# A change to a kernel

A Trainium2 kernel in Tile for eight cores. Each change is traced through the code before it is run; then its result is given, and at the end why.

## The inputs

From the reference program:

~~~python
D_MODEL = 2048
BATCH = 1
SEQ = 256
DEPTH = 2
CHUNK = 64
N_META = 16
N_MIXERS = 2
N_S5_LAYERS = (DEPTH + 1) // 2
N_ATT_LAYERS = DEPTH // 2
EPS = 1e-6
S5_WIDTH = D_MODEL // 2
S5_GROUP = 16
S5_GROUPS = S5_WIDTH // S5_GROUP
S5_STATE = 64
DT_MIN = 1e-3
DT_MAX = 1e-1
HEAD_DIM = 64
N_HEADS = D_MODEL // HEAD_DIM
N_KV = N_HEADS // 8
GQA = N_HEADS // N_KV
Q_WIDTH = N_HEADS * HEAD_DIM
KV_WIDTH = N_KV * HEAD_DIM
WINDOW = 128
WINDOW_CHUNKS = WINDOW // CHUNK
REL_BUCKETS = 32
REL_MAX_DIST = 128
D_FF = 4 * D_MODEL
kernel_name = "hybrid_s5_swa_sink_streaming_trunk"
~~~

The reference program's inputs, by name, type and shape, before any split over the cores:

~~~text
x: bfloat16 [1, 256, 2048]
meta_tokens: bfloat16 [16, 2048]
norm_mix_gain: bfloat16 [2, 2048]
norm_mlp_gain: bfloat16 [2, 2048]
s5_w_in: bfloat16 [1, 2048, 1024]
s5_log_dt: bfloat16 [1, 64]
s5_a_re: bfloat16 [1, 64, 64]
s5_a_im: bfloat16 [1, 64, 64]
s5_b_re: bfloat16 [1, 64, 64, 16]
s5_b_im: bfloat16 [1, 64, 64, 16]
s5_c_re: bfloat16 [1, 64, 16, 64]
s5_c_im: bfloat16 [1, 64, 16, 64]
s5_d: bfloat16 [1, 1024]
s5_w_glu: bfloat16 [1, 1024, 1024]
s5_b_glu: bfloat16 [1, 1024]
s5_w_out: bfloat16 [1, 1024, 2048]
attn_w_qkv: bfloat16 [1, 2048, 2560]
attn_q_gain: bfloat16 [1, 64]
attn_k_gain: bfloat16 [1, 64]
attn_sinks: bfloat16 [1, 32]
attn_w_o: bfloat16 [1, 2048, 2048]
rel_bias_table: bfloat16 [32, 32]
mlp_w1: bfloat16 [2, 2048, 8192]
mlp_w2: bfloat16 [2, 8192, 2048]
~~~

## The kernel

This version passes the check below. Parts that the changes do not touch are left out, as marked.

~~~python
import math
import numpy as np
import concourse.bass as bass
from concourse import mybir
BF = mybir.dt.bfloat16
F16 = mybir.dt.float16
F32 = mybir.dt.float32
ACT = mybir.ActivationFunctionType
ALU = mybir.AluOpType
AX = mybir.AxisListType
ALL = ("core_a", "core_b", "hbm")
GROUPS = [list(range(8))]
EPS = 1e-6
S0 = 2.0 ** -4
S1 = 2.0 ** -6
S2 = 2.0 ** -6
MASK = -1.0e30
W = 512
RUNS = [(-280, -91, 15), (-90, -64, 14), (-63, -46, 13), (-45, -32, 12), (-31, -23, 11), (-22, -16, 10), (-15, -12, 9),
        (-11, -8, 8), (-7, -7, 7), (-6, -6, 6), (-5, -5, 5), (-4, -4, 4), (-3, -3, 3), (-2, -2, 2), (-1, -1, 1), (0, 0, 0),
        (1, 1, 17), (2, 2, 18), (3, 3, 19), (4, 4, 20), (5, 5, 21), (6, 6, 22), (7, 7, 23), (8, 11, 24), (12, 15, 25),
        (16, 22, 26), (23, 31, 27), (32, 45, 28), (46, 63, 29), (64, 90, 30), (91, 231, 31)]
# ... lines 23 to 43 left out
def kernel(tc, ins, outs):
    nc = tc.nc
    out = outs[0]
    SYNC = mybir.DependencyInfo(mybir.DependencyClass.Sync, mybir.DependencyReason.DATA)
# ... lines 48 to 52 left out
    HALF = [dict(i=0, off=0, n=144, m0=16), dict(i=1, off=144, n=128, m0=0)]
    from contextlib import ExitStack
    es = ExitStack()
    with es:
        P = es.enter_context(tc.sbuf_pool(name="persist", bufs=1))
        PSM = es.enter_context(tc.psum_pool(name="psm", bufs=3))
        PSA = es.enter_context(tc.psum_pool(name="psa", bufs=5))
        def mm(shape, dt=F32, name="mm"):
            return PSM.tile(shape, dt, tag="mm", name=name)
        def pa(shape, dt=F32, name="pa"):
            return PSA.tile(shape, dt, tag="pa", name=name)
        Ar = [P.tile([128, 4, 8 * 2 * h["n"]], F16, name=f"Ar{h['i']}") for h in HALF]
# ... lines 65 to 68 left out
        EX = [4, 2]
        H1r = [P.tile([128, 8, 2 * h["n"] + EX[h["i"]]], F16, name=f"H1r{h['i']}") for h in HALF]
        H2r = [P.tile([128, 8, 2 * h["n"] + EX[h["i"]]], F16, name=f"H2r{h['i']}") for h in HALF]
        H3r = [H2r[i][:].rearrange("p r f -> p (r f)").bitcast(BF)[:, 0:8 * 258].rearrange("p (r f) -> p r f", r=8) for i in range(2)]
        Or = [H1r[i][:].rearrange("p r f -> p (r f)")[:, 0:2048].rearrange("p (r f) -> p r f", r=8) for i in range(2)]
        DP = es.enter_context(tc.tile_pool(name="dramp", bufs=1, space=bass.MemoryType.DRAM))
        OUTr = [H1r[i][:].rearrange("p r f -> p (r f)").bitcast(BF)[:, 0:2048].rearrange("p (r f) -> p r f", r=8) for i in range(2)]
        Tdr = DP.tile([4, W], BF, name="Tdr")
# ... lines 77 to 79 left out
        def bcast(dst, src, pat, rearr=False):
            s = cc.sems[sem_i[0]]
            sem_i[0] += 1
            inc = cc.remote_dma_broadcast_einops(dst, src, remote_sem=s, **({"rearrange": pat} if rearr else {"repeat": pat}))
            cc.wait_inc(s, inc, acquire=[dst])
        ident_b = P.tile([128, 128], BF, name="ident_b")
        ident_f = P.tile([128, 128], F32, name="ident_f")
        ident_h = P.tile([128, 128], F16, name="ident_h")
        ones_b = P.tile([128, 128], BF, name="ones_b")
        flip_b = P.tile([128, 128], BF, name="flip_b")
        ones_f = P.tile([128, 128], F32, name="ones_f")
        I32 = mybir.dt.int32
        tmp_rs = P.tile([128, 2, 8], F32, name="tmp_rs")
        def rsqrt_steps(y, x, shape, iters=2, tmp=None):
            p, n = shape
            t = (tmp if tmp is not None else tmp_rs[:, 0, :])[0:p, 0:n]
            out_ = [lambda: nc.vector.tensor_scalar(out=t.bitcast(I32), in0=x.bitcast(I32), scalar1=1, scalar2=None, op0=ALU.logical_shift_right),
                    lambda: nc.vector.tensor_scalar(out=y.bitcast(I32), in0=t.bitcast(I32), scalar1=-1.0, scalar2=float(0x5F3759DF), op0=ALU.mult, op1=ALU.add)]
            for _ in range(iters):
                out_ += [lambda: nc.vector.tensor_mul(t, y, y),
                         lambda: nc.vector.scalar_tensor_tensor(out=t, in0=t, scalar=-0.5, in1=x, op0=ALU.mult, op1=ALU.mult),
                         lambda: nc.vector.scalar_tensor_tensor(out=y, in0=t, scalar=1.5, in1=y, op0=ALU.add, op1=ALU.mult)]
            return out_
        def rsqrt(*a, **k):
            for f in rsqrt_steps(*a, **k):
                f()
        def weave(small, big):
            n = max(len(small), len(big))
            for q in range(n):
                for lst in (small, big):
                    for f in lst[q * len(lst) // n:(q + 1) * len(lst) // n]:
                        f()
        w1t = [P.tile([128, 16, 256], BF, name=f"w1_{j}") for j in range(4)]
        w2t = [P.tile([128, 16, 256], BF, name=f"w2_{j}") for j in range(4)]
        hT1 = P.tile([128, 2, 272], F32, name="hT1")
        hT2 = P.tile([128, 2, 272], F32, name="hT2")
        bias = P.tile([128, 4, 288], BF, name="bias")
        sink = P.tile([128, 4], F32, name="sink")
        nsink = P.tile([128, 4], F32, name="nsink")
        gml = P.tile([128, 2, 2], F32, name="gml")
        gmx = P.tile([128, 2], F32, name="gmx")
        qkg = P.tile([128, 1], F32, name="qkg")
# ... lines 122 to 124 left out
        def wload(dst, src, lag=4):
            ins_ = nc.sync.dma_start(out=dst, in_=src)
            if gate[0] is not None:
                tc.add_manual_dep(ins_.ins, gate[0].ins.name, SYNC, reason="gate")
            dma_log.append(ins_)
            if len(dma_log) > lag:
                tc.add_manual_dep(ins_.ins, dma_log[-lag - 1].ins.name, SYNC, reason="pace")
            return ins_
        SP5 = tc.sbuf_pool(name="s5pool", bufs=1)
        S = SP5.__enter__()
        V = nc.vector
        ET = mybir.EngineType
        MAN = {ET.PE, ET.DVE, ET.Activation, ET.Pool}
        ms_front = tc.manual_schedule(engines=MAN)
        ms_front.__enter__()
        MAGIC = 12582912.0
        TWO_PI = 6.283185
        NT = 145
        par_b = S.tile([128, 3, 4], BF, name="par_b")
        xm = S.tile([16, 2048], BF, name="xm", tag="tXM")
        xt = [S.tile([128, 2048], BF, name=f"xt{j}", tag=f"tX{j}") for j in range(2)]
        xm2 = S.tile([128, 256], BF, name="xm2")
        win_b = S.tile([128, 16, 128], BF, name="win_b", tag="tWB")
        gk = S.tile([128, 16], BF, name="gk")
        Bn = S.tile([128, 2, 4, 16], BF, name="Bn")
        cn = S.tile([128, 2, 2, 64], BF, name="cn")
        dcol = S.tile([128, 2], BF, name="dcol")
        xsl = [S.tile([128, 256], BF, name=f"xsl{j}") for j in range(2)]
        xsm = S.tile([16, 256], BF, name="xsm")
# ... lines 154 to 178 left out
        def load_mlp_w1(l, tiles, js, nq=2, lag=4):
            m = 16 // nq
            for t, j in zip(tiles, js):
                for q in range(nq):
                    wload(t[:, m * q:m * q + m, :], w1v[l][:, m * q:m * q + m, 256 * j:256 * j + 256], lag)
        def load_mlp_w2(l, tiles, js, nq=2, lag=4):
            m = 8 // nq
            for t, j in zip(tiles, js):
                tv = t[:].rearrange("p (r e) n -> p r e n", e=2)
                for q in range(nq):
                    for e in range(2):
                        wload(tv[:, m * q:m * q + m, e, :], w2v[l, j, :, m * q:m * q + m, e, :], lag)
        gtmp = P.tile([128, 6], BF, name="gtmp")
        qkt = P.tile([128, 2], BF, name="qkt")
        sinkb = P.tile([128, 4], BF, name="sinkb")
        tabb = S.tile([32, 4], BF, name="tabb")
        oneh = S.tile([32, W], BF, name="oneh")
        qkf = P.tile([128, 2], F32, name="qkf")
# ... lines 197 to 212 left out
        hpi = S.tile([128, 1], F32, name="hpi")
        V.memset(hpi[:], math.pi / 2.0)
        stx = S.tile([128, 3], F32, name="stx")
        rx = S.tile([128, 3], F32, name="rx")
        V.memset(stx[:, 2:3], 2048.0)
        nhalf = S.tile([128, 3], F32, name="nhalf")
        V.memset(nhalf[:], -0.5)
        junk = S.tile([128, 2048], BF, name="junk", tag="tsq")
        warm = S.tile([128, 2], F32, name="warm")
        nc.scalar.activation(out=warm[:, 0:1], in_=hpi[:], func=ACT.Exp)
        nc.gpsimd.memset(ident_f[:], 0.0)
        nc.gpsimd.affine_select(out=ident_f[:], in_=ident_f[:], compare_op=ALU.not_equal, fill=1.0, base=0, pattern=[[-1, 128]], channel_multiplier=1)
        nc.gpsimd.dma_start(out=gk[:], in_=ins["norm_mix_gain"][0].rearrange("(p k) -> p k", k=16))
        iot = S.tile([128, NT], F32, name="iot")
        nc.gpsimd.iota(iot[:], pattern=[[1, NT]], base=0, channel_multiplier=0, allow_small_or_imprecise_dtypes=True)
        Bd = S.tile([128, 2, 4 * 160], BF, name="Bd")
        nc.gpsimd.memset(Bd[:], 0.0)
        grp = S.tile([128, 16], F32, name="grp")
        nc.gpsimd.memset(grp[:], 1.0)
        nc.gpsimd.affine_select(out=grp[:], in_=grp[:], compare_op=ALU.is_ge, fill=0.0, base=0, pattern=[[-8, 16]], channel_multiplier=1)
        nc.gpsimd.affine_select(out=grp[:], in_=grp[:], compare_op=ALU.is_ge, fill=0.0, base=7, pattern=[[8, 16]], channel_multiplier=-1)
        V.tensor_copy(out=ident_b[:], in_=ident_f[:])
        V.tensor_copy(out=ident_h[:], in_=ident_f[:])
        wps = mm([128, 512], name="warm")
        for j in range(30):
            nc.tensor.matmul(wps[:, 0:128], lhsT=ones_b[:], rhs=ones_b[:], start=True, stop=True)
        G = nc.gpsimd
        gkf = S.tile([128, 16], F32, name="gkf")
        G.tensor_copy(out=gkf[:], in_=gk[:])
        xT, u16, gT, zT = {}, {}, {}, {}
        for h in HALF:
            xT[h["i"]] = S.tile([128, 16, h["n"]], BF, name=f"xT{h['i']}")
        def fill(n):
            fp = mm([128, 128], name="fill")
            for _ in range(n):
                nc.tensor.matmul(fp[:], lhsT=ones_b[:], rhs=ones_b[:], start=True, stop=True)
# ... lines 249 to 255 left out
            def copy():
                if eng:
                    nc.scalar.copy(out=dst, in_=tp[:])
                else:
                    V.tensor_copy(out=dst, in_=tp[:])
# ... lines 261 to 263 left out
        par = S.tile([128, 20, 4], F32, name="par")
        ARE, AIM, LDT, DT, LRE, LIM, MAG, TH, K_, FR, SN, CS, BRE, BIM, DEN, FRE, FIM, T1, T2, AB = [par[:, j, :] for j in range(20)]
        xx = S.tile([128, 4, NT], F32, name="xx", tag="txx")
        kk = S.tile([128, 4, NT], F32, name="kk", tag="tkk")
        ct = S.tile([128, 4, NT], F16, name="ct")
        st_ = S.tile([128, 4, NT], F16, name="st_")
        fch = [
            lambda: V.tensor_scalar(out=K_, in0=TH, scalar1=MAGIC, scalar2=MAGIC, op0=ALU.add, op1=ALU.subtract),
            lambda: V.tensor_mul(T1, ARE, ARE),
            lambda: V.tensor_sub(FR, TH, K_),
# ... lines 274 to 289 left out
        win = S.tile([128, 16, 128], F16, name="win")
        def gain_win(eng, k0, k1):
            eng.tensor_tensor(out=win[:, k0:k1, :], in0=win_b[:, k0:k1, :],
                              in1=gk[:, k0:k1].unsqueeze(2).to_broadcast([128, k1 - k0, 128]), op=ALU.mult)
        def gain_act(k):
            nc.scalar.activation(out=win[:, k, :], in_=win_b[:, k, :], func=ACT.Copy, scale=gkf[:, k:k + 1])
        mcol = S.tile([128, 1], F32, name="mcol")
        xmv = xm[:].rearrange("t (p k) -> t k p", k=16)
        transposes(0, 0, 0)
        transposes(0, 1, 0)
        V.tensor_copy(out=par[:, 0:3, :], in_=par_b[:])
        transposes(0, 2, 0)
        transposes(0, 3, 0)
        nc.scalar.activation(out=DT, in_=LDT, func=ACT.Exp)
        nc.scalar.activation(out=junk[:], in_=xt[0][:], func=ACT.Square, accum_out=stx[:, 0:1])
        tpm = mm([128, 16, 16], BF, name="xtm")
        for k in range(16):
# ... lines 307 to 309 left out
        V.tensor_scalar(out=TH, in0=LIM, scalar1=1.0 / (2.0 * math.pi), scalar2=None, op0=ALU.mult)
        nc.scalar.activation(out=MAG, in_=LRE, func=ACT.Exp)
        V.tensor_tensor(out=xx[:], in0=iot[:].unsqueeze(1).to_broadcast([128, 4, NT]), in1=TH.unsqueeze(2).to_broadcast([128, 4, NT]), op=ALU.mult)
        V.tensor_copy(out=xT[0][:, :, 0:16], in_=tpm[:])
        V.tensor_scalar(out=kk[:], in0=xx[:], scalar1=MAGIC, scalar2=MAGIC, op0=ALU.add, op1=ALU.subtract)
        for a in range(2):
            for ri in range(2):
                G.tensor_copy(out=Bd[64 * a:64 * a + 64, ri, :].rearrange("p (i q) -> p i q", q=160)[:, :, 16 * a:16 * a + 16], in_=Bn[64 * a:64 * a + 64, ri])
        CW = Ar[1][:, 2, 0:1920].rearrange("p (v f) -> p v f", v=3)
        dd = Ar[1][:, 3, 0:128].bitcast(BF)
        G.memset(CW, 0.0)
        BT = S.tile([128, 2, 4, 128], BF, name="BT")
# ... lines 322 to 328 left out
        for k in range(10, 12):
            gain_act(k)
        nc.scalar.activation(out=junk[:, 0:256], in_=xm2[:], func=ACT.Square, accum_out=mcol[:])
        gain_win(G, 0, 3)
        gain_win(G, 3, 6)
# ... lines 334 to 337 left out
        KORD = (6, 7, 8, 9, 0, 1, 2, 10, 11, 12, 13, 14, 15, 3, 4, 5)
        def proj(h, q0=0, q1=16):
            i, n, m0 = h["i"], h["n"], h["m0"]
            if q0 == 0:
                ups[i] = pa([128, n], name="ups")
            for q in range(q0, q1):
                k = KORD[q]
                nc.tensor.matmul(ups[i][:], lhsT=win[:, k, :], rhs=xT[i][:, k, :], start=q == 0, stop=q == 15)
# ... lines 346 to 349 left out
        V.tensor_copy(out=stx[0:16, 2:3], in_=mps[:])
        V.tensor_scalar(out=stx[:, 0:3:2], in0=stx[:, 0:3:2], scalar1=1.0 / 2048.0, scalar2=EPS, op0=ALU.mult, op1=ALU.add)
        G.tensor_tensor(out=rx[:, 0:3:2], in0=stx[:, 0:3:2], in1=nhalf[:, 0:3:2], op=ALU.pow)
        V.tensor_sub(xx[:], xx[:], kk[:])
        dgx = [S.tile([128, h["n"]], F32, name=f"dgx{h['i']}") for h in HALF]
        V.tensor_scalar(out=dgx[0][:, 16:144], in0=ident_f[:], scalar1=rx[:, 0:1], scalar2=None, op0=ALU.mult)
        V.tensor_scalar(out=dgx[0][0:16, 0:16], in0=ident_f[0:16, 0:16], scalar1=rx[0:16, 2:3], scalar2=None, op0=ALU.mult)
        V.tensor_scalar(out=kk[:].bitcast(I32), in0=xx[:].bitcast(I32), scalar1=0x7FFFFFFF, scalar2=None, op0=ALU.bitwise_and)
        for f in fch:
# ... lines 359 to 361 left out
        nc.scalar.activation(out=warm[:, 1:2], in_=hpi[:], func=ACT.Sin)
        nc.scalar.activation(out=ct[:], in_=kk[:], func=ACT.Sin, scale=-TWO_PI, bias=hpi[:])
        nc.scalar.activation(out=st_[:], in_=xx[:], func=ACT.Sin, scale=TWO_PI)
        nc.scalar.activation(out=SN, in_=FR, func=ACT.Sin, scale=TWO_PI)
        nc.scalar.activation(out=CS, in_=AB, func=ACT.Sin, scale=-TWO_PI, bias=hpi[:])
        G.memset(flip_b[:], 0.0)
        G.affine_select(out=flip_b[:], in_=flip_b[:], compare_op=ALU.not_equal, fill=1.0, base=-127, pattern=[[1, 128]], channel_multiplier=1)
        def bcast_rms(h):
            i, n, m0 = h["i"], h["n"], h["m0"]
            rps[i] = pa([128, n], name="rps")
            nc.tensor.matmul(rps[i][:, m0:n], lhsT=ones_f[:], rhs=dgx[i][:, m0:n], start=True, stop=True)
            if m0:
                nc.tensor.matmul(rps[i][:, 0:16], lhsT=ones_f[0:16, :], rhs=dgx[i][0:16, 0:16], start=True, stop=True, skip_group_check=True)
        def scale_u(h):
            i, n = h["i"], h["n"]
            rbc = S.tile([128, n], F32, name=f"rbc{i}")
            V.tensor_copy(out=rbc[:], in_=rps[i][:])
            u16[i] = Ar[1][:, 3, 128:256] if i else S.tile([128, n], F16, name="u0")[:]
            V.tensor_mul(u16[i], ups[i][:], rbc[:])
        b16, mt = {}, {}
        CT = [ct[:, :, 0:h["n"]] for h in HALF]
        ST = [st_[:, :, 0:h["n"]] for h in HALF]
        def drive(h, split):
            i, n = h["i"], h["n"]
            b16[i] = S.tile([128, 2, 4, n], F16, name=f"b16_{i}", tag="b16A" if i == 0 else "b16B")
            for ri in range(2):
                for j in range(2):
                    bps = pa([128, 2, n], name="bps")
                    for q in range(2):
                        nc.tensor.matmul(bps[:, q, :], lhsT=BT[:, ri, 2 * j + q, :], rhs=u16[i], start=True, stop=True)
                    if split and ri == 0:
                        V.tensor_copy(out=b16[i][:, ri, 2 * j:2 * j + 2, :], in_=bps[:])
                    else:
                        nc.scalar.copy(out=b16[i][:, ri, 2 * j:2 * j + 2, :], in_=bps[:])
# ... lines 396 to 400 left out
        mt[0] = S.tile([128, 4, 4, 144], F16, name="mt0", tag="tXM")
        mt[1] = S.tile([128, 4, 4, 128], F16, name="mt1")
        w16 = [S.tile([128, 2, 4, HALF[0]["n"]], F16, name="w16_0", tag="tX0"), None]
        pr = [S.tile([128, 4, 4, HALF[0]["n"]], F16, name="pr0", tag="tWB"), None]
# ... lines 405 to 413 left out
        Cc = S.tile([128, 2, 4, 16], F32, name="Cc")
# ... lines 415 to 420 left out
        df = S.tile([128, 2], F32, name="df")
        G.tensor_copy(out=df[:], in_=dcol[:])
        nc.scalar.activation(out=dd, in_=ident_f[:], func=ACT.Copy, scale=df[:, 0:1])
        fill(50)
        T4 = Ar[1][0:4, 3, 256:256 + W].bitcast(BF)
# ... lines 426 to 434 left out
        Cf = S.tile([128, 6, 4, 16], F32, name="Cf")
        fre_b = FRE.unsqueeze(2).to_broadcast([128, 4, 16])
        fim_b = FIM.unsqueeze(2).to_broadcast([128, 4, 16])
        bgl = P.tile([128, 1], F32, name="bgl")
# ... lines 439 to 444 left out
        for v_, (src, sg) in enumerate(((4, 1.0), (4, -1.0), (5, -1.0))):
            for a in range(2):
                dst = CW[64 * a:64 * a + 64, v_].rearrange("p (i q) -> p i q", q=160)[:, :, 16 * a:16 * a + 16]
                if a:
                    nc.scalar.activation(out=dst, in_=Cf[64 * a:64 * a + 64, src], func=ACT.Copy, scale=sg)
                else:
                    G.tensor_scalar(out=dst, in0=Cf[64 * a:64 * a + 64, src], scalar1=sg, scalar2=None, op0=ALU.mult)
        G.tensor_scalar(out=bgl[:], in0=df[:, 1:2], scalar1=0.5, scalar2=None, op0=ALU.mult)
        nc.scalar.activation(out=junk[:], in_=xt[1][:], func=ACT.Square, accum_out=stx[:, 1:2])
        def scan(i, ri, js, src):
            n = HALF[i]["n"]
            for j in js:
                init = 0.0 if i == 0 else wi[:, ri, j:j + 1]
                V.tensor_tensor_scan(out=w16[i][:, ri, j, :], data0=MAG[:, j:j + 1].to_broadcast([128, n]), data1=src[:, j, :],
                                     initial=init, op0=ALU.mult, op1=ALU.add)
        def emit_y(h):
            i, n = h["i"], h["n"]
# ... lines 462 to 467 left out
                    nc.tensor.matmul(yps[:], lhsT=CW[:, v_, 128 * j:128 * j + 128], rhs=pr[i][:, q, j, :], start=False, stop=(qi == 3 and j == 3))
            gT[i] = P.tile([128, n], F16, tag="gT", bufs=2, name=f"g{i}")
            last = nc.scalar.activation(out=gT[i][:], in_=yps[:], func=ACT.Gelu_apprx_tanh)
            bcast(Gr[i], gT[i][:], "R p f -> S p R f")
            if i == 0:
                gate[0] = last
                wload(w1t[2][:, 12:16, :], w1v[0][:, 12:16, 512:768], 3)
                for q in range(4):
                    wload(w1t[3][:, 4 * q:4 * q + 4, :], w1v[0][:, 4 * q:4 * q + 4, 768:1024], 3)
                gate[0] = None
                load_mlp_w2(0, w2t[0:2], range(2), 2, 3)
                load_mlp_w2(0, w2t[2:4], range(2, 4), 2)
        scan(0, 0, range(4), m1)
        V.tensor_mul(pr[0][:, 0], CT[0], w16[0][:, 0])
        V.tensor_sub(m3, m3, m4)
        G.tensor_mul(pr[0][:, 2], ST[0], w16[0][:, 0])
        scan(0, 1, range(4), m3)
        V.tensor_mul(pr[0][:, 1], ST[0], w16[0][:, 1])
        V.tensor_mul(pr[0][:, 3], CT[0], w16[0][:, 1])
        emit_y(HALF[0])
        xc2()
        xc3()
        w16[1] = S.tile([128, 2, 4, HALF[1]["n"]], F16, name="w16_1", tag="tX1")
        pr[1] = Ar[1][:, 1, :].rearrange("p (q j f) -> p q j f", q=4, j=4)
        V.tensor_scalar(out=stx[:, 1:2], in0=stx[:, 1:2], scalar1=1.0 / 2048.0, scalar2=EPS, op0=ALU.mult, op1=ALU.add)
        G.tensor_tensor(out=rx[:, 1:2], in0=stx[:, 1:2], in1=nhalf[:, 1:2], op=ALU.pow)
        wi = S.tile([128, 2, 4], F32, name="wi")
        wl = S.tile([128, 4, 4], F32, name="wl")
        c144, s144 = ct[:, :, 144], st_[:, :, 144]
        V.tensor_mul(wl[:, 0], w16[0][:, 0, :, 143], c144)
        V.tensor_mul(wl[:, 1], w16[0][:, 1, :, 143], s144)
        V.tensor_mul(wl[:, 2], w16[0][:, 1, :, 143], c144)
        V.tensor_mul(wl[:, 3], w16[0][:, 0, :, 143], s144)
        V.tensor_sub(wi[:, 0], wl[:, 0], wl[:, 1])
        V.tensor_add(wi[:, 1], wl[:, 2], wl[:, 3])
        V.tensor_scalar(out=dgx[1][:], in0=ident_f[:], scalar1=rx[:, 1:2], scalar2=None, op0=ALU.mult)
        V.tensor_scalar(out=gml[:, 0, :], in0=gtmp[:, 0:2], scalar1=S0, scalar2=None, op0=ALU.mult)
        V.tensor_scalar(out=gml[:, 1, :], in0=gtmp[:, 2:4], scalar1=S2, scalar2=None, op0=ALU.mult)
        V.tensor_scalar(out=gmx[:], in0=gtmp[:, 4:6], scalar1=S1, scalar2=None, op0=ALU.mult)
        proj(HALF[1])
        def glu(h):
            i, n = h["i"], h["n"]
            sp = pa([128, n], name="glu")
            for r in range(8):
                nc.tensor.matmul(sp[:], lhsT=wglu[:, r, :], rhs=Gr[i][:, r, :], start=r == 0, stop=r == 7)
            th = P.tile([128, n], F32, tag="th", name=f"th{i}")
            nc.scalar.activation(out=th[:], in_=sp[:], func=ACT.Tanh, scale=0.5, bias=bgl[:])
            zT[i] = P.tile([128, n], F16, tag="zT", bufs=2, name=f"z{i}")
            V.scalar_tensor_tensor(out=zT[i][:], in0=th[:], scalar=1.0, in1=gT[i][:], op0=ALU.add, op1=ALU.mult)
            bcast(Zr[i], zT[i][:], "R p f -> S p R f")
        def residual(h):
            i, off, n, m0 = h["i"], h["off"], h["n"], h["m0"]
            for b in range(2):
                tp = pa([128, n], BF, name="rtp")
                if m0:
                    nc.tensor.transpose(tp[:, 0:16], xsm[:, 128 * b:128 * b + 128], ident_b[0:16, 0:16])
                nc.tensor.transpose(tp[:, m0:n], xsl[i][:, 128 * b:128 * b + 128], ident_b[:])
                nc.scalar.copy(out=hT1[:, b, off:off + n], in_=tp[:])
        hooks = {}
        def at(key, ins_):
            if key in hooks:
                gate[0] = ins_
                hooks.pop(key)()
                gate[0] = None
        def send_h(h, hT, c0, n, m0, dst, gains, dt, tag, pe=0.0):
            i = h["i"]
            ex = 4 if m0 else 2
            pay = P.tile([128, 2 * n + ex], dt, tag=f"pay{i}{dt}", name=f"pay{tag}{i}")
            sq = P.tile([128, 2, n], BF, tag="sqh", name=f"sq{tag}{i}")
            if m0:
                V.memset(pay[:, 2 * n + 2:2 * n + 4], 0.0)
            nc.scalar.activation(out=sq[:, 0], in_=hT[:, 0, c0:c0 + n], func=ACT.Square)
            nc.scalar.activation(out=pay[:, 0:n], in_=hT[:, 0, c0:c0 + n], func=ACT.Copy, scale=gains[:, 0:1])
            nc.vector.tensor_mul(sq[:, 1], hT[:, 1, c0:c0 + n], hT[:, 1, c0:c0 + n])
            nc.vector.tensor_scalar(out=pay[:, n:2 * n], in0=hT[:, 1, c0:c0 + n], scalar1=gains[:, 1:2], scalar2=None, op0=ALU.mult)
            yield pe, 0.3 if tag == "h3" and i == 1 else 0.95
            stp = pa([128, 2], name="stp")
            for b in range(2):
                nc.tensor.matmul(stp[:, 0:1], lhsT=sq[:, b, m0:n], rhs=ones_b[:, 0:1], start=b == 0, stop=b == 1)
            pf = pay[:, 2 * n:2 * n + ex].bitcast(F32)
            if m0:
                for b in range(2):
                    nc.tensor.matmul(stp[0:16, 1:2], lhsT=sq[:, b, 0:16], rhs=ones_b[:, 0:1], start=b == 0, stop=b == 1, skip_group_check=True)
                V.tensor_copy(out=pf[0:16, 1:2], in_=stp[0:16, 1:2])
            last = V.tensor_copy(out=pf[:, 0:1], in_=stp[:, 0:1])
            bcast(dst.rearrange("p r f -> p (r f)").bitcast(I32).rearrange("p (r f) -> p r f", r=8), pay[:].bitcast(I32), "R p f -> S p R f")
            at((tag, i), last)
            if tag == "h3":
                done.add(i)
                if i == 0:
                    turn_h3(h)
            yield 0.1, 3.4
        def mean_sq(h, buf, n, m0, tag):
            i = h["i"]
            ex = 2 if m0 else 1
            ss = Q.tile([128, 2], F32, tag=f"ss{i}", name=f"ss{tag}{i}")
            f = buf.rearrange("p r f -> p (r f)").bitcast(F32).rearrange("p (r f) -> p f r", r=8)
            V.tensor_reduce(out=ss[:, 0:ex], in_=f[:, n:n + ex, :], axis=AX.X, op=ALU.add)
            V.tensor_scalar(out=ss[:, 0:ex], in0=ss[:, 0:ex], scalar1=1.0 / 2048.0, scalar2=EPS, op0=ALU.mult, op1=ALU.add)
            return ss
        def w_out(h):
            i, off, n, m0 = h["i"], h["off"], h["n"], h["m0"]
            for b in range(2):
                op = pa([128, n], name="op")
                for r in range(8):
                    nc.tensor.matmul(op[:], lhsT=wout[:, r, 128 * b:128 * b + 128], rhs=Zr[i][:, r, :], start=r == 0, stop=r == 7)
                V.scalar_tensor_tensor(out=hT1[:, b, off:off + n], in0=op[:], scalar=0.5, in1=hT1[:, b, off:off + n], op0=ALU.mult, op1=ALU.add)
        def send_h1(h):
            return send_h(h, hT1, h["off"], h["n"], h["m0"], H1r[h["i"]][:], gml[:, 0, :], F16, "h1")
        residual(HALF[0])
        bcast_rms(HALF[1])
        scale_u(HALF[1])
        fill(2)
        glu(HALF[0])
        drive(HALF[1], False)
        q1, q2, q3, q4 = [mt[1][:, q] for q in range(4)]
        G.tensor_mul(q3, CT[1], b16[1][:, 1])
        V.tensor_mul(q1, CT[1], b16[1][:, 0])
        V.tensor_mul(q2, ST[1], b16[1][:, 1])
        G.tensor_mul(q4, ST[1], b16[1][:, 0])
        V.tensor_add(q1, q1, q2)
        residual(HALF[1])
        scan(1, 0, (0, 1), q1)
        fill(24)
        w_out(HALF[0])
        sa = send_h1(HALF[0])
        next(sa)
        fill(7)
        next(sa)
        scan(1, 0, (2, 3), q1)
        V.tensor_sub(q3, q3, q4)
        scan(1, 1, range(4), q3)
        fill(40)
        V.tensor_mul(pr[1][:, 0], CT[1], w16[1][:, 0])
        V.tensor_mul(pr[1][:, 2], ST[1], w16[1][:, 0])
        V.tensor_mul(pr[1][:, 1], ST[1], w16[1][:, 1])
        V.tensor_mul(pr[1][:, 3], CT[1], w16[1][:, 1])
        V.tensor_copy(out=qkf[:], in_=qkt[:])
        V.tensor_copy(out=sink[:], in_=sinkb[:])
        V.tensor_scalar(out=nsink[:], in0=sink[:], scalar1=-1.0, scalar2=None, op0=ALU.mult)
        V.tensor_scalar(out=qkg[:], in0=qkf[:, 0:1], scalar1=qkf[:, 1:2], scalar2=0.125, op0=ALU.mult, op1=ALU.mult)
        ms_front.__exit__(None, None, None)
        SP5.__exit__(None, None, None)
        def skew(c, n):
            t = Tdr[:]
            return bass.AP(t.tensor, t.offset + c - 127, [[1, 128], [W, 4], [1, n]])
        L = es.enter_context(tc.sbuf_pool(name="late", bufs=1, reuse_waits="tile"))
        Q = L
        wqkv = L.tile([128, 16, 384], BF, name="wqkv")
        wo = L.tile([128, 16, 256], BF, name="wo")
        w1n = [L.tile([128, 16, 256], BF, name=f"w1n_{j}") for j in range(2)] + w1t[0:2]
        w2n = [L.tile([128, 16, 256], BF, name=f"w2n_{j}") for j in range(2)] + w2t[0:2]
# ... lines 620 to 622 left out
        def load_q(q):
            wload(wqkv[:, 4 * q:4 * q + 4, 0:256], qv[:, 4 * q:4 * q + 4, bass.ds(pid * 256, 256)], 3)
        def load_attn():
            load_q(0)
            load_q(1)
            wload(wqkv[:, :, 256:320], qv[:, :, bass.ds(kvo + 2048, 64)], 3)
            wload(wqkv[:, :, 320:384], qv[:, :, bass.ds(kvo + 2304, 64)], 3)
            load_q(2)
            load_q(3)
        def load_attn2():
            wload(bias[:, :, 0:272], skew(136, 272), 3)
            for q in range(4):
                wload(wo[:, 4 * q:4 * q + 4, :], wov[:, 4 * q:4 * q + 4, :], 3)
            load_mlp_w1(1, w1n[0:2], range(2), 4, 4)
        kTA = [L.tile([128, 144], F16, name=f"kTA{q}") for q in range(2)]
        kTB = [L.tile([128, 208], F16, name=f"kTB{q}") for q in range(2)]
# ... lines 639 to 642 left out
        vA = L.tile([128, 192], F16, name="vA")
        vAm = L.tile([80, 192], F16, name="vAm")
        PtA = L.tile([128, 4, 144], F16, name="PtA")
        PtB = L.tile([128, 4, 208], F16, name="PtB")
        vB = L.tile([128, 192], F16, name="vB")
        vBm = L.tile([80, 192], F16, name="vBm")
# ... lines 649 to 656 left out
        MM = 0.068
        def mlp0(h):
# ... lines 659 to 663 left out
            dgb = Q.tile([128, 2, 144], BF, tag="dg", name=f"dg{i}")
            hi = Q.tile([128, 2], BF, tag="dgh", name=f"hi{i}")
            lo = Q.tile([128, 2], F32, tag="dgl", name=f"lo{i}")
            hf = Q.tile([128, 2], F32, tag="dgf", name=f"hf{i}")
# ... lines 668 to 675 left out
            r2 = Q.tile([128, n], F32, tag="r2", name=f"r2_{i}")
            a2 = Q.tile([128, 8, n], F16, tag=f"a2{i}", name=f"a2_{i}")
            for j in range(4):
                ps = mm([128, 2, n], name="up")
                t = Q.tile([128, 2, n], F32, tag="upt", bufs=2, name="upt")
                v = Q.tile([128, 2, n], F32, tag="upv", bufs=1, name="upv")
# ... lines 682 to 689 left out
                if j == 0:
                    bp = pa([128, n], name="r2ps")
                    for q in range(2):
                        nc.tensor.matmul(bp[:, m0:n], lhsT=ones_b[:], rhs=dgb[:, q, m0:m0 + 128], start=q == 0, stop=q == 1)
                    if m0:
                        for q in range(2):
                            nc.tensor.matmul(bp[:, 0:16], lhsT=ones_b[0:16, :], rhs=dgb[0:16, q, 0:16], start=q == 0, stop=q == 1, skip_group_check=True)
                    V.tensor_copy(out=r2[:], in_=bp[:])
                nc.scalar.activation(out=t[:], in_=ps[:], func=ACT.Relu)
                E = nc.gpsimd if i else V
                E.tensor_mul(v[:], t[:], r2[:].unsqueeze(1).to_broadcast([128, 2, n]))
                last = E.tensor_mul(a2[:, 2 * j:2 * j + 2, :], v[:], t[:])
                bcast(A0r[i][j], a2[:, 2 * j:2 * j + 2, :].rearrange("p b f -> p (b f)"), "R p f -> S p R f")
                if j == 3 - 2 * i:
                    at(("up0", i), last)
                yield 8 * MM, 0.0
            ps = [mm([128, n], name="dn") for b in range(2)]
            for j, b in ((0, 0), (0, 1), (1, 0), (1, 1), (2, 0), (2, 1), (3, 0), (3, 1)):
                for k in range(16):
                    r, e = divmod(k, 2)
                    nc.tensor.matmul(ps[b][:], lhsT=w2t[j][:, k, 128 * b:128 * b + 128], rhs=A0r[i][j][:, r, n * e:n * e + n],
                                     start=j + k == 0, stop=j + k == 18)
                    if k == 7:
                        yield 8 * MM, 0.0
                if j == 3:
                    V.scalar_tensor_tensor(out=hT2[:, b, off:off + n], in0=ps[b][:], scalar=16.0, in1=hT1[:, b, off:off + n], op0=ALU.mult, op1=ALU.add)
                if j + b < 4:
                    yield 8 * MM, 0.0
            yield "lat"
            yield from send_h(h, hT2, off, n, m0, H2r[i][:], gmx, F16, "h2", 8 * MM)
        def attention(h):
            i, off, n, m0 = h["i"], h["off"], h["n"], h["m0"]
            buf = H2r[i][:]
            if i == 0:
                masks()
                V.memset(nh[:], -0.5)
            ss = mean_sq(h, buf, n, m0, "at")
            ns = 6 if m0 else 5
            st = Q.tile([128, 6], F32, tag="st", bufs=2, name="st")
            rt = Q.tile([128, 6], F32, tag="rt", bufs=2, name="rt")
            sv = Q.tile([128, 2], F32, tag="sv", bufs=2, name="sv")
            rv = Q.tile([128, 2], F32, tag="rv", bufs=2, name="rv")
            sq = Q.tile([128, 5, 66], F32, tag="sqq", name="sqq")
            V.tensor_scalar(out=sq[:, :, 64:65].rearrange("p a o -> p (a o)"), in0=ss[:, 0:1].to_broadcast([128, 5]), scalar1=EPS * S1 * S1, scalar2=None, op0=ALU.mult)
            V.tensor_scalar(out=sv[:, 0:1], in0=ss[:, 0:1], scalar1=S1 * S1, scalar2=None, op0=ALU.mult)
            if i:
                nc.gpsimd.tensor_tensor(out=rv[:, 0:1], in0=sv[:, 0:1], in1=nh[:, 0:1], op=ALU.pow)
            qpt = pa([128, 512], name="qp")
            qp = qpt[:, 0:384]
            if i == 0:
                mpt = pa([16, 128], name="mp")
                mp = mpt[:]
                sqm = Q.tile([16, 66], F32, name="sqm")
                V.tensor_scalar(out=sqm[:, 64:65], in0=ss[0:16, 1:2], scalar1=EPS * S1 * S1, scalar2=None, op0=ALU.mult)
                V.memset(st[:, 5:6], 1.0)
                V.memset(sv[:, 1:2], 1.0)
                V.tensor_scalar(out=sv[0:16, 1:2], in0=ss[0:16, 1:2], scalar1=S1 * S1, scalar2=None, op0=ALU.mult)
                nc.gpsimd.tensor_tensor(out=rv[:], in0=sv[:], in1=nh[:, 0:2], op=ALU.pow)
                mt_ = pa([128, 16], name="mt")
                for k in range(16):
                    r, b = divmod(k, 2)
                    nc.tensor.matmul(mt_[:], lhsT=wqkv[:, k, 256:384], rhs=buf[:, r, b * n:b * n + 16], start=k == 0, stop=k == 15)
                mts = Q.tile([128, 16], F32, name="mts")
                nc.scalar.copy(out=mts[:], in_=mt_[:])
                yield 0.6, 0.3
                nc.tensor.transpose(mp, mts[:], ident_f[:])
                nc.scalar.activation(out=sqm[:, 0:64], in_=mp[:, 0:64], func=ACT.Square, scale=0.125)
                V.tensor_reduce(out=st[0:16, 5:6], in_=sqm[:, 0:65], axis=AX.X, op=ALU.add)
                yield 0.1, 0.0
            for k in range(16):
                r, b = divmod(k, 2)
                nc.tensor.matmul(qp, lhsT=buf[:, r, b * n + m0:(b + 1) * n], rhs=wqkv[:, k, :], start=k == 0, stop=k == 15, skip_group_check=True)
            nc.scalar.activation(out=sq[:, :, 0:64], in_=qp[:, 0:320].rearrange("p (a d) -> p a d", d=64), func=ACT.Square, scale=0.125)
            V.tensor_reduce(out=st[:, 0:5], in_=sq[:, :, 0:65], axis=AX.X, op=ALU.add)
            nc.gpsimd.tensor_tensor(out=rt[:, 0:ns], in0=st[:, 0:ns], in1=nh[:, 0:ns], op=ALU.pow)
            if i == 0:
                nc.scalar.activation(out=vA[:, 64:128], in_=qp[:, 320:384], func=ACT.Copy, scale=rv[:, 0:1])
                nc.scalar.activation(out=vB[0:64, 64:128], in_=qp[64:128, 320:384], func=ACT.Copy, scale=rv[64:128, 0:1])
            else:
                nc.scalar.activation(out=vB[64:128, 64:128], in_=qp[0:64, 320:384], func=ACT.Copy, scale=rv[0:64, 0:1])
                nc.scalar.activation(out=vBm[0:64, 64:128], in_=qp[64:128, 320:384], func=ACT.Copy, scale=rv[64:128, 0:1])
            qn = Q.tile([128, 6, 64], F16, tag="qn", bufs=2, name="qn")
            V.tensor_scalar(out=qn[:, 4:6, :], in0=qp[:, 256:320].unsqueeze(1).to_broadcast([128, 2, 64]), scalar1=rt[:, 4:5], scalar2=None, op0=ALU.mult)
            if i == 0:
                km = Q.tile([16, 2, 64], F16, name="km")
                nc.scalar.activation(out=km[:], in_=mp[:, 0:64].unsqueeze(1).to_broadcast([16, 2, 64]), func=ACT.Copy, scale=rt[0:16, 5:6])
                nc.scalar.activation(out=vAm[0:16, 64:128], in_=mp[:, 64:128], func=ACT.Copy, scale=rv[0:16, 1:2])
                nc.scalar.activation(out=vBm[64:80, 64:128], in_=mp[:, 64:128], func=ACT.Copy, scale=rv[0:16, 1:2])
            V.tensor_tensor(out=qn[:, 0:4, :], in0=qp[:, 0:256].rearrange("p (a d) -> p a d", d=64), in1=rt[:, 0:4].unsqueeze(2).to_broadcast([128, 4, 64]), op=ALU.mult)
            yield 3.2, 2.6
            vt = vA if i == 0 else vB
            tkt = pa([128, 144], F16, name="tk")
            tq = pa([128, 2, 128], F16, name="tq")
            nc.tensor.transpose(tkt[:, 16:144], qn[:, 4:6, :].rearrange("p a d -> p (a d)"), ident_h[:])
            if i == 0:
                nc.tensor.transpose(tkt[:, 0:16], km[:].rearrange("p a d -> p (a d)"), ident_h[0:16, 0:16])
            for j in (0, 1):
                nc.tensor.transpose(tq[:, j, :], qn[:, 2 * j:2 * j + 2, :].rearrange("p a d -> p (a d)"), ident_h[:])
            if i == 0:
                for q in range(2):
                    s = slice(64 * q, 64 * q + 64)
                    V.tensor_copy(out=kTA[q][s, :], in_=tkt[s, :])
                kT, bs, nk = kTA, bias[:, :, 128:272], 144
            else:
                for q in range(2):
                    s = slice(64 * q, 64 * q + 64)
                    V.tensor_copy(out=kTB[q][s, 64:192], in_=tkt[s, 16:144])
                kT, bs, nk = kTB, bias[:, :, 80:288], 208
            qT = Q.tile([128, 2, 128], F16, tag="qT", bufs=2, name="qT")
            nc.scalar.activation(out=qT[:], in_=tq[:], func=ACT.Copy, scale=qkg[:])
            yield 0.27 + 0.05 * (1 - i), 0.8
            Pt = (PtA, PtB)[i]
            mx = Q.tile([128, 4], F32, tag="mx", bufs=2, name="mx")
            nm = Q.tile([128, 4], F32, tag="nm", bufs=2, name="nm")
            sm = Q.tile([128, 4], F32, tag="sm", bufs=2, name="sm")
            ek = Q.tile([128, 4], F32, tag="ek", bufs=2, name="ek")
            for pr_ in range(2):
                sp = pa([128, 2, nk], name="sp")
                c2 = slice(2 * pr_, 2 * pr_ + 2)
                for q in range(2):
                    nc.tensor.matmul(sp[:, q, :], lhsT=qT[:, pr_, :], rhs=kT[q][:], start=True, stop=False)
                    nc.tensor.matmul(sp[:, q, :], lhsT=flip_b[:], rhs=bs[:, 2 * pr_ + q, :], start=False, stop=True)
                V.tensor_reduce(out=mx[:, c2], in_=sp[:], axis=AX.X, op=ALU.max)
                V.scalar_tensor_tensor(out=nm[:, c2], in0=mx[:, c2], scalar=-1.0, in1=nsink[:, c2], op0=ALU.mult, op1=ALU.min)
                V.tensor_add(ek[:, c2], sink[:, c2], nm[:, c2])
                for q in range(2):
                    hh = 2 * pr_ + q
                    nc.scalar.activation(out=Pt[:, hh, 0:nk], in_=sp[:, q, :], func=ACT.Exp, bias=nm[:, hh:hh + 1], accum_out=sm[:, hh:hh + 1])
                    if q == 0:
                        nc.scalar.activation(out=ek[:, c2], in_=ek[:, c2], func=ACT.Exp)
            for pr_ in range(2):
                c2 = slice(2 * pr_, 2 * pr_ + 2)
                V.tensor_add(sm[:, c2], sm[:, c2], ek[:, c2])
                V.reciprocal(sm[:, c2], sm[:, c2])
                for q in range(2):
                    hh = 2 * pr_ + q
                    V.tensor_scalar(out=Pt[:, hh, 0:nk], in0=Pt[:, hh, 0:nk], scalar1=sm[:, hh:hh + 1], scalar2=None, op0=ALU.mult)
            if i == 0:
# ... lines 828 to 839 left out
            pT1 = Q.tile([128, 4, 128], F16, tag="pT1", bufs=2, name="pT1")
            pT2 = Q.tile([128, 4, 128], F16, tag="pT2", bufs=2, name="pT2")
# ... lines 842 to 857 left out
            oT = Q.tile([128, 256], F16, tag="oT", bufs=2, name="oT")
# ... lines 859 to 865 left out
        nh = P.tile([128, 6], F32, name="nh")
        def masks():
            V.memset(bias[64:128, :, 208:272], MASK)
            V.tensor_copy(out=bias[:, :, 272:288], in_=bias[:, :, 0:16])
        def attn_out(h):
            i, off, n, m0 = h["i"], h["off"], h["n"], h["m0"]
            c0 = off + m0
            for b in range(2):
                ps = pa([128, 128], name="wops")
                for k in range(16):
                    r, pr_ = divmod(k, 2)
                    nc.tensor.matmul(ps[:], lhsT=wo[:, k, 128 * b:128 * b + 128], rhs=Or[i][:, r, 128 * pr_:128 * pr_ + 128], start=k == 0, stop=k == 15)
                V.tensor_add(hT2[:, b, c0:c0 + 128], hT2[:, b, c0:c0 + 128], ps[:])
                if b == 0:
                    yield 16 * MM, 0.0
            yield from send_h(h, hT2, c0, 128, 0, H3r[i], gml[:, 1, :], BF, "h3", 16 * MM)
        h3ts = {}
        late = []
        def flush_late():
            if late and late[0] is not None:
                late[0]()
            late[:] = [None]
        def turn_h3(h):
            i, off, m0 = h["i"], h["off"], h["m0"]
            tp = pa([128, 2, 128], name="h3tp")
            c0 = off + m0
            for b in range(2):
                nc.tensor.transpose(tp[:, b, :], hT2[:, b, c0:c0 + 128], ident_f[:])
            h3t = Q.tile([128, 256], F32, tag="h3t", name=f"h3t{i}")
            nc.scalar.copy(out=h3t[:], in_=tp[:].rearrange("p b f -> p (b f)"))
            h3ts[i] = h3t
        def mlp1(h):
# ... lines 898 to 903 left out
            a2 = Q.tile([128, 8, n], BF, tag=f"a2{i}", name=f"a2b_{i}")
            for j in range(4):
# ... lines 906 to 909 left out
                        nc.tensor.matmul(ps[:, mb, :], lhsT=w1n[j][:, k, 128 * mb:128 * mb + 128], rhs=buf[:, r, b * n:(b + 1) * n], start=k == 0, stop=k == 15)
                        if k == 7:
                            yield 8 * MM, 0.0
                    if mb == 0:
                        yield 8 * MM, 0.0
                t = Q.tile([128, 2, n], F32, tag="upt", bufs=2, name="upt")
                nc.scalar.activation(out=t[:], in_=ps[:], func=ACT.Relu)
                (V if i else nc.gpsimd).tensor_mul(a2[:, 2 * j:2 * j + 2, :], t[:], t[:])
                def share(j=j):
                    bcast(A1r[i][j], a2[:, 2 * j:2 * j + 2, :].rearrange("p b f -> p (b f)"), "R p f -> S p R f")
                if i == 0 and j == 3 and not late:
                    late.append(share)
                else:
                    share()
                if j < 3:
                    yield 8 * MM, 0.0
            if i:
                turn_h3(h)
            h3t = h3ts[i]
            yield 0.3 * i, 0.0
            cols = ((0, 176), (176, 256))
            dps = [mm([128, c1 - c0_], name="dn") for c0_, c1 in cols]
            fo = Q.tile([128, 256], BF, tag="fo", bufs=1, name="fo")
            dst = out[0, 128 * i:128 * i + 128, :].rearrange("p (r f) -> p r f", r=8)
            for j, c in [(j, c) for c in range(2) for j in range(4)] if i else [(j, c) for j in range(4) for c in range(2)]:
                f0, f1 = cols[c]
                if i == 0 and j == 3:
                    flush_late()
                cost = 8 * MM * (f1 - f0) / 128.0
                for k in range(16):
                    r, e = divmod(k, 2)
                    nc.tensor.matmul(dps[c][:], lhsT=A1r[i][j][:, r, n * e:n * e + n], rhs=w2n[j][:, k, f0:f1],
                                     start=j + k == 0, stop=j + k == 18)
                    if k == 7:
                        yield cost, 0.0
                if j == 3:
                    V.scalar_tensor_tensor(out=fo[:, f0:f1], in0=dps[c][:], scalar=ss[:, 0:1], in1=h3t[:, f0:f1], op0=ALU.mult, op1=ALU.add)
                    bcast(OUTr[i][:, :, f0:f1], fo[:, f0:f1], "R p f -> S p R f")
                    if i:
                        nc.sync.dma_start(out=dst[:, :, f0:f1], in_=OUTr[i][:, :, f0:f1])
                yield cost, 0.0
            if not i:
                nc.sync.dma_start(out=out[0, 128 * i:128 * i + 128, :], in_=OUTr[i].rearrange("p r f -> p (r f)"))
            yield 0.0, 0.0
        def chain(h):
            if h["i"] == 1:
                emit_y(h)
                yield 1.0, 2.8
                glu(h)
                nc.scalar.activation(out=bgl[:], in_=bgl[:], func=ACT.Exp)
                yield 0.6, 4.4
                w_out(h)
                yield from send_h1(h)
            yield "dense"
            yield from mlp0(h)
            if h["i"] == 1:
                yield "kv"
            yield from attention(h)
            yield from attn_out(h)
            yield "dense"
            yield from mlp1(h)
        done = set()
        gens = [chain(h) for h in HALF]
        ready = [0.0, 0.5]
        mode = ["dense", "lat"]
        blocked = [False, False]
        live = [True, True]
        clock = 0.0
        with tc.manual_schedule(engines=MAN):
            while any(live):
                for c in range(2):
                    if blocked[c] and 0 in done:
                        blocked[c] = False
                cand = [c for c in range(2) if live[c] and not blocked[c]]
                now = [c for c in cand if ready[c] <= clock + 1e-6]
                if not now:
                    nxt = min(ready[c] for c in cand)
                    if nxt - clock > 0.6:
                        fill(int((nxt - clock - 0.3) * 9))
                    clock = nxt
                    continue
                c = min(now, key=lambda q: (mode[q] == "dense", q))
                try:
                    y = next(gens[c])
                except StopIteration:
                    live[c] = False
                    continue
                if y == "kv":
                    blocked[c] = 0 not in done
                elif isinstance(y, str):
                    mode[c] = y
                else:
                    clock += y[0]
                    ready[c] = clock + y[1]
~~~

## The check

Each version is built for the chip and then run in the instruction-level simulator with its race detector on. The run must end, and the outputs must be finite and agree with the reference within bounds. A version can fail by a data race, a semaphore race, a deadlock, NaN or inf, wrong values, a read of memory that it has not written, or a refusal by the build. The simulator fills memory that was never written with NaN and refuses most reads of bytes that still belong to an earlier tile. Tile gives a tile its slot at its first write; tiles of one tag take their slots in the order in which the code first writes them, while other ready work may be reordered; a deadlock over slots is found when the kernel is built.

## Change 1, to the kernel above

~~~diff
--- before.py
+++ after.py
@@ -529,6 +529,7 @@
                 gate[0] = ins_
                 hooks.pop(key)()
                 gate[0] = None
+        mode = ["dense", "lat"]
         def send_h(h, hT, c0, n, m0, dst, gains, dt, tag, pe=0.0):
             i = h["i"]
             ex = 4 if m0 else 2
@@ -540,7 +541,11 @@
             nc.scalar.activation(out=pay[:, 0:n], in_=hT[:, 0, c0:c0 + n], func=ACT.Copy, scale=gains[:, 0:1])
             nc.vector.tensor_mul(sq[:, 1], hT[:, 1, c0:c0 + n], hT[:, 1, c0:c0 + n])
             nc.vector.tensor_scalar(out=pay[:, n:2 * n], in0=hT[:, 1, c0:c0 + n], scalar1=gains[:, 1:2], scalar2=None, op0=ALU.mult)
+            was = mode[i]
+            if tag != "h1":
+                mode[i] = "hot"
             yield pe, 0.3 if tag == "h3" and i == 1 else 0.95
+            mode[i] = was
             stp = pa([128, 2], name="stp")
             for b in range(2):
                 nc.tensor.matmul(stp[:, 0:1], lhsT=sq[:, b, m0:n], rhs=ones_b[:, 0:1], start=b == 0, stop=b == 1)
@@ -751,15 +756,15 @@
                     nc.tensor.matmul(mt_[:], lhsT=wqkv[:, k, 256:384], rhs=buf[:, r, b * n:b * n + 16], start=k == 0, stop=k == 15)
                 mts = Q.tile([128, 16], F32, name="mts")
                 nc.scalar.copy(out=mts[:], in_=mt_[:])
-                yield 0.6, 0.3
-                nc.tensor.transpose(mp, mts[:], ident_f[:])
-                nc.scalar.activation(out=sqm[:, 0:64], in_=mp[:, 0:64], func=ACT.Square, scale=0.125)
-                V.tensor_reduce(out=st[0:16, 5:6], in_=sqm[:, 0:65], axis=AX.X, op=ALU.add)
-                yield 0.1, 0.0
             for k in range(16):
                 r, b = divmod(k, 2)
                 nc.tensor.matmul(qp, lhsT=buf[:, r, b * n + m0:(b + 1) * n], rhs=wqkv[:, k, :], start=k == 0, stop=k == 15, skip_group_check=True)
+            if i == 0:
+                nc.tensor.transpose(mp, mts[:], ident_f[:])
             nc.scalar.activation(out=sq[:, :, 0:64], in_=qp[:, 0:320].rearrange("p (a d) -> p a d", d=64), func=ACT.Square, scale=0.125)
+            if i == 0:
+                nc.scalar.activation(out=sqm[:, 0:64], in_=mp[:, 0:64], func=ACT.Square, scale=0.125)
+                V.tensor_reduce(out=st[0:16, 5:6], in_=sqm[:, 0:65], axis=AX.X, op=ALU.add)
             V.tensor_reduce(out=st[:, 0:5], in_=sq[:, :, 0:65], axis=AX.X, op=ALU.add)
             nc.gpsimd.tensor_tensor(out=rt[:, 0:ns], in0=st[:, 0:ns], in1=nh[:, 0:ns], op=ALU.pow)
             if i == 0:
@@ -971,7 +976,6 @@
         done = set()
         gens = [chain(h) for h in HALF]
         ready = [0.0, 0.5]
-        mode = ["dense", "lat"]
         blocked = [False, False]
         live = [True, True]
         clock = 0.0
@@ -988,7 +992,7 @@
                         fill(int((nxt - clock - 0.3) * 9))
                     clock = nxt
                     continue
-                c = min(now, key=lambda q: (mode[q] == "dense", q))
+                c = min(now, key=lambda q: (mode[q] == "dense", mode[q] != "hot", q))
                 try:
                     y = next(gens[c])
                 except StopIteration:
~~~

### Trace

1. The diff, in order.
 - `mode = ["dense", "lat"]` moves from beside `gens` to before `send_h`.
 - `send_h` saves `mode[i]`, sets `"hot"` for tags other than `h1`, yields, then restores. No tile is touched.
 - `attention(0)` loses two yields. The `mp` transpose moves after the sixteen `qp` matmuls, and the `sqm` Square and reduce after the `sq` Square. This touches PSUM tag `pa`, `mts`, `sqm` and `st`.
 - The second `mode` definition goes.
 - The selection key gains `mode[q] != "hot"`.

2. Is `mode` bound at every use? The first is `sa = send_h1(HALF[0])`, where `was = mode[0]` is `"dense"`. The list now exists before `send_h`, and the loop's `mode[c] = y` changes the same list. For `h1` nothing is set, and the restore writes back the same value. No string yield of the same chain falls between save and restore, so none is overwritten.

3. When does `"hot"` change an order? Chain 0 sends `h2` after `yield "lat"`, and already beats chain 1 through `q`. Chain 1 in `h2` also comes from `"lat"`, and its key (False, False, 1) now beats chain 0's (False, True, 0) in attention. Chain 1's `h3` is sent after chain 0's own; chain 0 is then normally dense and loses either way. The effect is that chain 1's statistics segment is emitted earlier against chain 0's attention.

4. The moved transpose, i = 0. First writes in tag `pa` were `mt_`, `mp`, `qp`; now they are `mt_`, `qp`, `mp`. A slot is given at first write, so the `pa(...)` call order is immaterial. Three of five slots are in use, each its own bank. TensorE order is 16 `mt_` matmuls, 16 `qp` matmuls, then the transpose. The transpose waits for `nc.scalar.copy(out=mts[:], in_=mt_[:])`, which stands on the ACT queue before the `sq` Square and needs only `mt_`. So no cycle: ACT copy, then Square of `qp`, then Square of `mp`.

5. Are values kept? `qp` has `start=k == 0` at its first matmul and a bank of its own. The Trainium skill's PSUM page says that `first_mm` clears bits over its bank and the quadrants written, so the later transpose into another bank cannot disturb it; `qp` is also complete by then. `sqm[:, 64:65]` is written by VectorE before, columns 0:64 by the moved Square, and the reduce reads 0:65. `st[:, 5:6]` gets `memset` 1.0, then rows 0:16 from the reduce, all before the `pow` into `rt[:, 0:ns]` with `ns = 6`. `km`, `vAm` and `vBm` read `mp` later still. For i = 1 neither conditional runs, and `mpt` is not named.

6. Does dropping the yields leave a tile open across chains? Formerly `qpt` and `mpt` were unwritten at the first yield. Now all three are written and read before `yield 3.2, 2.6`. Other printed `pa` users also finish within a segment: `stp`, `tkt`, `tq`, `sp`, `wops`. Part of `attention` is left out and is not guessed at.

7. Tag `sqh` in the persistent pool has one buffer and does stay open over `send_h`'s first yield. Suppose chain 1 has written `sq` for `h2`, and chain 0 reaches its `h3` Square before chain 1 resumes. ACT and VectorE then wait for chain 1's `stp` matmuls. TensorE reaches those after chain 0's `wops` matmuls. Chain 0's `tensor_add` that frees `ps` stands on VectorE before the waiting `tensor_mul`. TensorE is therefore not held, and `sq` is released. The hot priority shortens this window.

8. Tag `mm` has three buffers; `dn` holds two over yields. Could chain 0 start `mlp1` while chain 1 still holds its two from `mlp0`? Dense against dense favours chain 0, whose second `dn` would then lack a slot behind TensorE order. Chain 1 needs about 8 × 16 × 0.068 = 8.7 µs for each of its two matmul phases. Chain 0's printed waits (0.95, 3.4, 2.6, 0.8, 0.95, 3.4), plus those of the left-out lines, give it time. The removed yields take away one gap of 0.3 µs and 0.7 µs of modelled work. That shift is small, but the clock cannot be run fully through the left-out yields. Once chain 1 yields `"lat"` it beats dense work.

9. Broadcasts take semaphores from `sem_i` in emission order. Their number is unchanged, and the schedule depends only on Python numbers, so every core gets the same order. `h3t` has one buffer: chain 0's `mlp1` yields leave it ready at once, so it still reads `h3t0` before chain 1's dense `turn_h3`.

10. No fault was found. The riskiest new access is the transpose of `mts` behind the `qp` matmuls; it is closed by `nc.scalar.copy(out=mts[:], in_=mt_[:])` standing earlier on ACT. The remaining doubt is a slot cycle in `mm` from the altered interleaving. The forecast is a pass.

Verdict before the run: it passes the check (chance of passing: 85 in 100).

### Result

The version passed the check.

## Why change 1 passed

A near version read memory that it had not written, or went out of bounds:

~~~text
concourse.bass_interp.WorkerFailure: Worker process crashed during simulation: 1 (exit code 1), 2 (exit code 1), 3 (exit code 1), 4 (exit code 1), 6 (exit code 1), 7 (exit code 1), 8 (exit code 1)
Worker 1 raised RuntimeError: Attempt to read data for sbuf tensor H1r0_105 (id: 8) accessed memory that's uninitialized
(The other workers' errors are in this exception's `raised`, and on stderr.)
~~~

From that version to this one:

~~~diff
--- before.py
+++ after.py
@@ -543,7 +543,7 @@
             nc.vector.tensor_scalar(out=pay[:, n:2 * n], in0=hT[:, 1, c0:c0 + n], scalar1=gains[:, 1:2], scalar2=None, op0=ALU.mult)
             was = mode[i]
+            if tag != "h1":
+                mode[i] = "hot"
             yield pe, 0.3 if tag == "h3" and i == 1 else 0.95
-            mode[i] = "hot"
-            yield 0.0, 0.0
             mode[i] = was
             stp = pa([128, 2], name="stp")
@@ -757,13 +757,13 @@
                 mts = Q.tile([128, 16], F32, name="mts")
                 nc.scalar.copy(out=mts[:], in_=mt_[:])
-                yield 0.6, 0.3
-                nc.tensor.transpose(mp, mts[:], ident_f[:])
-                nc.scalar.activation(out=sqm[:, 0:64], in_=mp[:, 0:64], func=ACT.Square, scale=0.125)
-                V.tensor_reduce(out=st[0:16, 5:6], in_=sqm[:, 0:65], axis=AX.X, op=ALU.add)
-                yield 0.1, 0.0
             for k in range(16):
                 r, b = divmod(k, 2)
                 nc.tensor.matmul(qp, lhsT=buf[:, r, b * n + m0:(b + 1) * n], rhs=wqkv[:, k, :], start=k == 0, stop=k == 15, skip_group_check=True)
+            if i == 0:
+                nc.tensor.transpose(mp, mts[:], ident_f[:])
             nc.scalar.activation(out=sq[:, :, 0:64], in_=qp[:, 0:320].rearrange("p (a d) -> p a d", d=64), func=ACT.Square, scale=0.125)
+            if i == 0:
+                nc.scalar.activation(out=sqm[:, 0:64], in_=mp[:, 0:64], func=ACT.Square, scale=0.125)
+                V.tensor_reduce(out=st[0:16, 5:6], in_=sqm[:, 0:65], axis=AX.X, op=ALU.add)
             V.tensor_reduce(out=st[:, 0:5], in_=sq[:, :, 0:65], axis=AX.X, op=ALU.add)
             nc.gpsimd.tensor_tensor(out=rt[:, 0:ns], in0=st[:, 0:ns], in1=nh[:, 0:ns], op=ALU.pow)
~~~

The easiest place to break is a count outside the scheduler loop. The front drives half 0's `h1` send by hand: `sa = send_h1(HALF[0])`, `next(sa)`, `fill(7)`, `next(sa)`. In the passing version `send_h` yields twice. The first `next` stops at `yield pe, ...`. The second runs `mode[i] = was`, the `stp` matmuls, the copies into `pf` and `bcast(dst...)`, and stops at `yield 0.1, 3.4`. So the push into `H1r[0]` is emitted before `mlp0` is, and `cc.wait_inc(s, inc, acquire=[dst])` declares the count that this core's later reads of `H1r[0]` wait for; the call itself holds no engine.

The near version had `mode[i] = "hot"` and `yield 0.0, 0.0` after the first yield. The second `next(sa)` stopped there, nothing printed resumes `sa` afterwards, and the broadcast into `H1r[0]` was never emitted, nor the `wait_inc` that would have held its readers. The message names `H1r0_105` as uninitialized, which fits exactly. The reader is likely `mlp0`, whose `H1r` reads are left out. Half 1 goes through `yield from send_h1(h)`, which would pass an extra yield through.

This change marks the chain hot before the first of the two existing yields, so no pause is added. The deciding rule comes from the code: a generator emits only as far as its `next` calls carry it. The test `tag != "h1"` also keeps the hand-driven send from altering `mode`.

The `attention` lines that also differ do not name `H1r`, so they do not make this fault. The moved `mp` transpose keeps its producer `mts` earlier and a bank of its own.

On a chip. No chip run of this version is shown, and a pass in the simulator leaves that open.

The trace in hindsight. The forecast was right. Steps 4 and 5 settled the moved transpose soundly. The gap lies in step 2: it reached `sa = send_h1(HALF[0])` but looked only at `mode`, and never matched the two `next(sa)` calls with the two yields of `send_h`. The omission cost nothing here, because the change leaves that number of yields as it was; step 10's choice of the riskiest new access is not refuted by the near version. Steps 3, 7, 8 and 9 rest on an interleaving that left-out yields of `mlp0` and `attention` help to decide. The pass settles, for the built schedule, the doubt about a slot cycle in `mm`.

To carry over. When a change edits the yields of a generator that emits instructions, find every caller that drives it with a fixed number of `next` calls and check that the last one still passes the sends and writes that later code reads.
